# A change to a kernel

A Trainium2 kernel in raw Bass for eight cores. Each change is traced through the code before it is run; then its result is given, and at the end why.

## The inputs

From the reference program:

~~~python
D_MODEL = 1024
BATCH = 1
SEQ = 1024
DEPTH = 1
PLE_DIM = 256
HG_WIDTH = 512
HG_HEADS = 4
HG_DK = HG_WIDTH // HG_HEADS
HG_CHUNK = 64
AT_WIDTH = D_MODEL - HG_WIDTH
AT_HEAD_DIM = 64
AT_Q_HEADS = AT_WIDTH // AT_HEAD_DIM
AT_KV_HEADS = 2
AT_GROUP = AT_Q_HEADS // AT_KV_HEADS
WINDOW = 128
D_FF = 2816
CONV_W = 3
EPS = 1e-6
MASK_VALUE = -1e30
LB_FLOOR = 1e-30
SPLIT_SIZES = [HG_WIDTH, HG_WIDTH, HG_WIDTH, HG_WIDTH, AT_WIDTH,
               AT_KV_HEADS * AT_HEAD_DIM, AT_KV_HEADS * AT_HEAD_DIM]
IN_WIDTH = sum(SPLIT_SIZES)
kernel_name = "hymba_style_hgrn2_swa_sink_convffn_ple"
_drawn_inputs = setup_inputs
def setup_inputs(seed: int = 0) -> dict:
    key = jax.random.key(seed)
    ks = jax.random.split(key, 20)
    f32 = jnp.float32
    nrm = lambda k, shape, s: jax.random.normal(k, shape, f32) * s
    res_scale = (2.0 * DEPTH) ** -0.5
    return {
        "x": nrm(ks[0], (BATCH, SEQ, D_MODEL), 1.0),
        "p": nrm(ks[1], (DEPTH, BATCH, SEQ, PLE_DIM), 1.0),
        "g_mix": 1.0 + nrm(ks[2], (DEPTH, D_MODEL), 0.02),
        "w_in": nrm(ks[3], (DEPTH, D_MODEL, IN_WIDTH), D_MODEL ** -0.5),
        "lb_logits": nrm(ks[4], (DEPTH, HG_WIDTH), 0.1),
        "hg_norm_g": 1.0 + nrm(ks[5], (DEPTH, HG_WIDTH), 0.02),
        "attn_sinks": nrm(ks[6], (DEPTH, AT_Q_HEADS), 0.5),
        "w_out": nrm(ks[7], (DEPTH, D_MODEL, D_MODEL), D_MODEL ** -0.5 * res_scale),
        "g_ffn": 1.0 + nrm(ks[8], (DEPTH, D_MODEL), 0.02),
        "w_up": nrm(ks[9], (DEPTH, D_MODEL, 2 * D_FF), D_MODEL ** -0.5),
        "conv_w": nrm(ks[10], (DEPTH, CONV_W, D_FF), CONV_W ** -0.5),
        "conv_b": nrm(ks[11], (DEPTH, D_FF), 0.01),
        "w_down": nrm(ks[12], (DEPTH, D_FF, D_MODEL), D_FF ** -0.5 * res_scale),
        "g_ple": 1.0 + nrm(ks[13], (DEPTH, D_MODEL), 0.02),
        "w_ple_gate": nrm(ks[14], (DEPTH, D_MODEL, D_MODEL), D_MODEL ** -0.5),
        "w_ple_up": nrm(ks[15], (DEPTH, PLE_DIM, D_MODEL), PLE_DIM ** -0.5 * res_scale),
        "g_final": 1.0 + nrm(ks[16], (D_MODEL,), 0.02),
    }
def setup_inputs(seed=0):
    import zlib
    import numpy as np
    out = dict(_drawn_inputs(seed))
    spreads = {}
    factors = {'g_mix': 8.0,
     'hg_norm_g': 28.605,
     'attn_sinks': 200.0,
     'g_ffn': 5.658,
     'conv_b': 33.57,
     'g_ple': 200.0,
     'g_final': 23.358,
     'w_ple_gate': 9.067}
    for name, (base, spread) in spreads.items():
        noise = np.random.default_rng([zlib.crc32(name.encode()), seed]).standard_normal(out[name].shape)
        drawn = base * np.exp(spread * noise) if base else spread * noise
        out[name] = __import__('jax').numpy.asarray(drawn.astype(out[name].dtype))
    for name, factor in factors.items():
        out[name] = (out[name] * factor).astype(out[name].dtype)
    return out
~~~

## The kernel

This version passes the check below. Parts that the changes do not touch are left out, as marked.

~~~python
from contextlib import ExitStack
import numpy as np
import concourse.bass as bass
import concourse.mybir as mybir
F32 = mybir.dt.float32
F32R = mybir.dt.float32r
BF16 = mybir.dt.bfloat16
U16 = mybir.dt.uint16
ALU = mybir.AluOpType
ACT = mybir.ActivationFunctionType
AX = mybir.AxisListType
NCORES = 8
P = 128
S = 1024
D = 1024
OWN = S // NCORES
HALO = 2
OH = OWN + HALO
KEYS = OWN + P + 2
KT = D // P
NT = S // P
HH = 4
HW = HH * P
QH, KVH, DH = 8, 2, 64
GR = QH // KVH
F = 2816
FT = F // P
PD = 256
PK = PD // P
EPS = 1e-6
MASK_VALUE = -1e30
LB_FLOOR = 1e-30
LEVELS = 7
HALF = 512
G_MIX, G_FFN, G_PLE = 0, KT, 2 * KT
CONV_W = 3 * KT
CONV_B = CONV_W + 3 * FT
LB = CONV_B + FT
HGG = LB + HH
NVEC = HGG + HH
UNIT = 1024
SLOTS = 11
SPLIT_SLOTS = 4
GT_FROM, GT_EVERY = 2, 2
UP_LEAD = 4
GATE_LEAD = 3
EARLY_DOWN = 4
LAST_DOWN = FT - 4
WARM = 8
# ... lines 50 to 64 left out
def gate_tile(i):
    n, odd = divmod(i - GT_FROM, GT_EVERY)
    return n if not odd and 0 <= n < KT else None
UNITS = unit_order()
AT = {u: i for i, u in enumerate(UNITS)}
SPLIT = {u: i for i, u in enumerate([u for u in UNITS if u[0] in "VKZE"] + [("D", i) for i in range(FT)])}
WHOLE = {u: i for i, u in enumerate(u for u in UNITS if u[0] in "QAGOUW")}
def trunk_kernel(nc, srcs, vecs_d, masks_d, level_mask_d, sink_d, sink_halo_d, pT_d, g_final_d, out_d):
    ctx = ExitStack()
    with ctx:
        def sb(scope, name, shape, dt=F32):
            return scope.enter_context(nc.sbuf_tensor(name, shape, dt))
        def sem(name):
            return ctx.enter_context(nc.semaphore(name))
        ident = sb(ctx, "ident", [P, P])
        ident_b = sb(ctx, "ident_b", [P, P], BF16)
        ones = sb(ctx, "ones", [P, P])
# ... lines 82 to 97 left out
        fk_last = sb(ctx, "fk_last", [P, 2, HH])
# ... lines 99 to 112 left out
            v_tok = sb(scope, "v_tok", [P, NT, HW])
# ... lines 114 to 119 left out
        with ExitStack() as scope:
            R = sb(scope, "R", [P, S])
# ... lines 122 to 160 left out
                q_all = sb(inner, "q_all", [P, HH, OH])
                Ql = sb(inner, "Ql", [P, HH, P + 2])
                attT = sb(inner, "attT", [P, HW])
                S2 = sb(inner, "S2", [P, HW])
                S1 = sb(inner, "S1", [P, HW])
                probsT = sb(inner, "probsT", [P, QH, 2 * P + HALO])
                osq = sb(inner, "osq", [P, HH, OH])
                aq_halo = sb(inner, "aq_halo", [P, GR * HALO])
# ... lines 169 to 173 left out
                zg = sb(inner, "zg", [P, HH, OH])
                sg = sb(inner, "sg", [P, HH, OH])
                o_sb = sb(inner, "o_sb", [P, HH, OH])
                o_col = sb(inner, "o_col", [P, 2, HH])
# ... lines 178 to 185 left out
            k_row = sb(scope, "k_row", [1, HW])
            aqT = sb(scope, "aqT", [P, GR, OH])
# ... lines 188 to 201 left out
        B = [ctx.enter_context(nc.psum_tensor(f"B{n}", [P, HALF], F32)) for n in range(8)]
        FIRST = (("V", 0), ("x", 0))
        FIRST_TILES = 2
        def piece(kind, n):
            cut = UNIT // 2 if kind == "V" else FIRST_TILES * P
            return slice(0, cut) if n == 0 else slice(cut, UNIT)
# ... lines 208 to 223 left out
        def slot(unit):
            if unit[0] == "D" and unit[1] < EARLY_DOWN:
                return wd_early[:, unit[1], :]
            return ring[:, AT[unit] % SLOTS, :]
        def arrived(eng, unit):
            if unit not in AT:
                eng.wait_ge(s["early_down_in"], 16 * EARLY_DOWN)
                return
            if unit in FIRST:
                eng.wait_ge(s["first_" + unit[0].lower()], 16)
            eng.wait_ge(slot_in[AT[unit] % SLOTS], 16 * (AT[unit] // SLOTS) + 16)
        def freed(eng, unit):
            kind, n = unit
            if kind == "x":
                eng.wait_ge(s["u_lo"], n + 1)
                eng.wait_ge(s["squared"], n + 1)
                eng.wait_ge(s["x_kept"], n + 1)
            elif unit in SPLIT:
                eng.wait_ge(s["w_lo"], SPLIT[unit] + 1)
            else:
                eng.wait_ge(s["whole_used"], WHOLE[unit] + 1)
        def early_down(sp, ns):
            for n in ns:
                sp.dma_start(slot(("D", n)), srcs["D"][n]).then_inc(s["early_down_in"], 16)
        def gate_weights(sp, ns):
            for n in ns:
                sp.dma_start(gt_raw[:, n, :], srcs["T"][n]).then_inc(s["gate_w_in"], 16)
        def turned(k):
            return B[(6, 7, 3, 0)[k // 2]][:, P * (k % 2):P * (k % 2) + P]
        def parts(unit):
            return sp_hi[:, SPLIT[unit] % SPLIT_SLOTS, :], sp_lo[:, SPLIT[unit] % SPLIT_SLOTS, :]
        def vec(at, n=0):
            return vecs[:, at + n:at + n + 1]
        def halves(n):
            return slice(HALF * n, HALF * n + HALF)
        def pair(n):
            return B[n][:, 0:2 * OH].rearrange("p (a c) -> p a c", a=2)
        def head(j, g):
            return 4 * (j // 2) + 2 * g + j % 2
        def low(t, b):
            return t.rearrange("p (c two r) -> p c two r", two=2, r=b)[:, :, 0, :]
        def high(t, b):
            return t.rearrange("p (c two r) -> p c two r", two=2, r=b)[:, :, 1, :]
        def total(l):
            if l == 0:
                return f_own[:, :, :].rearrange("p a c -> p (a c)")
            at = sum(HW >> m for m in range(1, l))
            return totals[:, at:at + (HW >> l)]
        SCORE_BANK = (6, 7, 1, 0)
        A_BANK, B_BANK = (3, 6, 7), (4, 5, 2)
        OUT_BANK = (6, 7, 4, 5)
        CHUNKS = ((0, 512, 4), (512, 768, 5), (768, 1024, 2))
        STORES = ((0, 320), (320, 640), (640, 1024))
        SETUP_STEPS = 6
        block = ctx.enter_context(nc.Block())
        @block.sync
        def _(sp):
# ... lines 281 to 285 left out
            for i, unit in enumerate(UNITS):
# ... lines 287 to 292 left out
                if unit == ("O", 4):
# ... lines 294 to 298 left out
                    sp.wait_ge(s["scored"], GR)
                    sp.wait_ge(s["halo_out"], 1)
                    gate_weights(sp, (1,))
                elif unit == ("O", 6):
                    sp.wait_ge(s["probs_turned"], GR)
                    sp.wait_ge(s["k_level"], LEVELS - 1)
                    sp.wait_ge(s["q_level"], LEVELS + 1)
                    sp.wait_ge(s["halo_turned"], 1)
                    gate_weights(sp, range(2, 5))
                elif unit == ("O", 7):
                    sp.wait_ge(s["o_ready"], 2)
                    sp.wait_ge(s["attended"], 2)
                    sp.wait_ge(s["o_summed"], 1)
                    early_down(sp, range(2))
                elif unit == ("U", 1):
                    sp.wait_ge(s["y_hg"], 1)
# ... lines 315 to 333 left out
            nc.gpsimd.tensor_copy(ident_b[:, :], ident[:, :]).then_inc(s["setup"], 1)
# ... lines 335 to 356 left out
                nc.gpsimd.tensor_copy(fk_last[:, 1, a:a + 1], Kg[:, P:P + 1]).then_inc(s["own_kept"], 1)
# ... lines 358 to 393 left out
        def _(act):
            act.dma_start(vecs[:, :], vecs_d).then_inc(s["vecs_in"], 16)
            def split_high(unit):
                n = SPLIT[unit]
                arrived(act, unit)
                if n >= SPLIT_SLOTS:
                    act.wait_ge(s["split_used"], n - SPLIT_SLOTS + 1)
                nc.scalar.activation(parts(unit)[0], slot(unit), ACT.Copy).then_inc(s["w_hi"], 1)
# ... lines 402 to 441 left out
            def gates(a):
                act.wait_ge(s["z_ready"], 2 * a + 2)
                if a:
                    act.wait_ge(s["kd_ready"], a)
                    act.wait_ge(s["own_kept"], a)
                nc.scalar.activation(Fg[:, :], Zg[:, :], ACT.Sigmoid).then_inc(s["sig"], 1)
                nc.scalar.activation(Kg[:, :], Zg[:, :], ACT.Sigmoid, scale=-1.0).then_inc(s["sig"], 1)
            def decayed_keys_out(a):
                act.wait_ge(s["kd_turned"], a + 1)
                if a:
                    act.wait_ge(s["state_done"], a)
                nc.scalar.activation(kd_tok[:, 0:HALF], B[0][:, :], ACT.Copy)
                nc.scalar.activation(kd_tok[:, HALF:(NT - 1) * P], B[1][:, 0:(NT - 1) * P - HALF],
                                     ACT.Copy).then_inc(s["kd_out"], 1)
# ... lines 456 to 489 left out
            for h in range(4):
                nc.scalar.activation(probs[:, h, :], probs[:, h, :], ACT.Copy,
                                     scale=sden[:, 4, h:h + 1]).then_inc(s["normed_act"], 1)
            for j in range(0, GR, 2):
                act.wait_ge(s["probs_turned"], j + 1)
                nc.scalar.activation(probsT[:, 2 * j:2 * j + 2, 0:2 * P],
                                     B[SCORE_BANK[j]][:, :].rearrange("p (a c) -> p a c", a=2), ACT.Copy).then_inc(s["probsT_act"], 1)
            act.wait_ge(s["halo_turned"], 1)
            for g in range(KVH):
                own_heads = probsT[:, :, 2 * P:2 * P + HALO].rearrange("p (j g i) t -> p g j i t", g=KVH, i=2)[:, g]
                nc.scalar.activation(own_heads, B[3][:, 400 + 8 * g:408 + 8 * g].rearrange(
                    "p (j i t) -> p j i t", i=2, t=HALO), ACT.Copy)
            nc.scalar.activation(probsT_last[:, :, :].rearrange("p a c -> p (a c)"), B[3][0:1, 416:432],
                                 ACT.Copy).then_inc(s["halo_probsT"], 1)
            for n in range(2):
                act.wait_ge(s["o_ready"], n + 1)
                nc.scalar.activation(osq[:, 2 * n:2 * n + 2, :], pair(4 + n), ACT.Square).then_inc(s["o_squared"], 1)
                nc.scalar.activation(o_sb[:, 2 * n:2 * n + 2, :], pair(4 + n), ACT.Copy).then_inc(s["o_out"], 1)
            for n in range(2):
                act.wait_ge(s["attended"], n + 1)
                nc.scalar.activation(yT[:, HH + 2 * n:HH + 2 * n + 2, :], pair(6 + n), ACT.Copy).then_inc(s["y_att"], 1)
            for n in range(2):
                c = slice(0, 3) if n == 0 else slice(3, HH)
                act.wait_ge(s["zg_ready"], n + 1)
                nc.scalar.activation(sg[:, c, :], zg[:, c, :], ACT.Sigmoid).then_inc(s["sig_g"], 1)
            act.wait_ge(s["split_used"], SPLIT[("E", PK - 1)] + 1)
            for half in range(2):
                nc.scalar.activation(embed[:, halves(half)], B[half][:, :], ACT.Copy).then_inc(s["embed_out"], 1)
            act.dma_start(g_final[:, :], g_final_d.to_broadcast([P, D])).then_inc(s["gain_in"], 16)
            for n in range(KT):
# ... lines 520 to 527 left out
            def gate_high(n):
                act.wait_ge(s["gate_w_in"], 16 * KT)
                act.wait_ge(s["w_lo"], SPLIT[("D", min(n, EARLY_DOWN - 1))] + 1)
                nc.scalar.activation(gt_hi[:, n, :], gt_raw[:, n, :], ACT.Copy).then_inc(s["gate_w_hi"], 1)
# ... lines 532 to 568 left out
        def _(pe):
# ... lines 570 to 620 left out
            def forget(a, within=None):
                n = 4 + 2 * (a % 2)
                if a >= 2:
                    pe.wait_ge(s["z_ready"], 2 * a - 2)
                else:
                    pe.wait_ge(s["v_out_act"], n // 2 + 1)
                    pe.wait_ge(s["v_out_dve"], n // 2 + 1)
                project(("Z", a), [B[n][:, :], B[n + 1][:, :]], [halves(0), halves(1)],
                        within).then_inc(s["split_used"], 1)
            def turn_decayed_keys(a):
                pe.wait_ge(s["kd_ready"], a + 1)
                if a:
                    pe.wait_ge(s["kd_out"], a)
                else:
                    pe.wait_ge(s["keys_out"], 2)
                for t in range(NT - 1):
                    tr = nc.tensor.transpose(B[t // 4][:, P * (t % 4):P * (t % 4) + P],
                                             Zg[:, P * (t + 1):P * (t + 2)], ident[:, :])
                tr.then_inc(s["kd_turned"], 1)
            def state(a):
                pe.wait_ge(s["kd_out"], a + 1)
                for t in range(NT - 1):
                    mm = nc.tensor.matmul(B[2][:, P * a:P * a + P], kd_tok[:, P * t:P * t + P],
                                          v_tok[:, t + 1, P * a:P * a + P], start=(t == 0), stop=(t == NT - 2))
                mm.then_inc(s["state_done"], 1)
            def spread_rstd():
                for half in range(2):
                    pe.wait_ge(s["diag_ready"], half + 1)
                    nc.tensor.matmul(B[2 + half][:, :], ones_r[:, :], dg_hi[:, halves(half)], start=True, stop=False)
                    nc.tensor.matmul(B[2 + half][:, :], ones_r[:, :], dg_lo[:, halves(half)], start=False,
                                     stop=True).then_inc(s["spread"], 1)
# ... lines 652 to 660 left out
            def whole(unit, dst, rhs, ks=range(KT)):
                arrived(pe, unit)
                w = slot(unit)
                for k in ks:
                    mm = nc.tensor.matmul(dst, w[:, P * k:P * k + P], rhs(k), start=(k == 0), stop=(k == KT - 1))
                if k == KT - 1:
                    mm.then_inc(s["whole_used"], 1)
            def own(k):
                return u_own[:, k, :]
# ... lines 670 to 674 left out
                    state(HH - 2)
            turn_decayed_keys(HH - 1)
            pe.wait_ge(s["z_ready"], 2 * HH)
            for n in range(GR):
                whole(("A", n), pair(6 + n // 2)[:, n % 2, :], own)
                if n == 0:
                    state(HH - 1)
                    pe.wait_ge(s["own_kept"], HH)
                    pe.wait_ge(s["av_out"], 1)
                    for a in range(HH):
                        tr = nc.tensor.transpose(B[3][0:1, P * a:P * a + P], fk_last[:, 1, a:a + 1], ident[:, :])
                    tr.then_inc(s["krow_turned"], 1)
            pe.wait_ge(s["krow_out"], 1)
            for a in range(HH):
                c = slice(P * a, P * a + P)
                mm = nc.tensor.matmul(B[3][:, c], k_row[0:1, c], v_tok[0:1, 1, c], start=True, stop=True)
            mm.then_inc(s["rank_one"], 1)
            pe.wait_ge(s["aq_out"], 2)
            pe.wait_ge(s["masks_ready"], 1)
            pe.wait_ge(s["setup"], SETUP_STEPS)
            def score_pair(j):
                if j == 1:
                    pe.wait_ge(s["kd_out"], HH)
                for n in (2 * j, 2 * j + 1):
                    nc.tensor.matmul(B[SCORE_BANK[n]][:, :].rearrange("p (i k) -> p i k", i=2), ident_b[:, :],
                                     masks_b[:, 0:2 * P].unsqueeze(1).to_broadcast([P, 2, 2 * P]), start=True, stop=False)
                for i in range(2):
                    for n in (2 * j, 2 * j + 1):
                        g = n % KVH
                        rows = slice(DH * g, DH * g + DH)
                        mm = nc.tensor.matmul(B[SCORE_BANK[n]][:, 2 * P * i:2 * P * i + 2 * P],
                                              aqT[rows, 2 * j + i, 0:P], akT[rows, 0:2 * P], start=False, stop=(i == 1))
                        if i:
                            mm.then_inc(s["scored"], 1)
            def halo_score(g):
                pe.wait_ge(s["halo_out"], 1)
                pe.wait_ge(s["state_last"], 1)
                if g:
                    pe.wait_ge(s["halo_scored"], g)
                rows = slice(DH * g, DH * g + DH)
                dst = B[3][0:8, (P + 1) * g:(P + 1) * g + P + 1]
                nc.tensor.matmul(dst, aq_halo[rows, :], akT[rows, P:2 * P + 1], start=True, stop=False)
                mm = nc.tensor.matmul(dst, ident_b[0:8, 0:8], masks_b[0:8, 2 * P:3 * P + 1], start=False, stop=True)
                mm.then_inc(s["halo_scored"], 1)
            def level(l):
                bank = 4 + (l + 1) % 2
                if l < 0:
                    pe.wait_ge(s["q_ready"], 2)
                    pe.wait_ge(s["own_kept"], HH)
                else:
                    pe.wait_ge(s["q_level"], l + 1)
                    if l:
                        pe.wait_ge(s["k_level"], l)
                        pe.wait_ge(s["picked"], l)
                for a in range(HH):
                    if l < 0:
                        mm = nc.tensor.matmul(B[bank][:, P * a:P * a + P], k_own[:, a, :], q_all[:, a, 0:P],
                                              start=True, stop=True)
                    else:
                        b = 1 << l
                        mm = nc.tensor.matmul(B[bank][:, 64 * a:64 * a + 64].rearrange("p (c r) -> p c r", r=b),
                                              k_own[:, a, :], low(Ql[:, a, 0:P], b), start=True, stop=True)
                mm.then_inc(s["level_product"], 1)
            def output_gate(n, ks=range(KT)):
                if n == 0:
                    pe.wait_ge(s["state_out"], 1)
                whole(("G", n), B[2][:, OH * n:OH * n + OH] if n < 3 else B[3][:, 0:OH], own, ks)
            def turn_probs(j):
                pe.wait_ge(s["normed_act" if j < 2 else "normed"], 2 * j + 2 if j < 2 else 1)
                for i in range(2):
                    for t in range(2):
                        tr = nc.tensor.transpose(B[SCORE_BANK[j]][:, P * (2 * i + t):P * (2 * i + t) + P],
                                                 probs[:, 2 * j + i, P * t:P * t + P], ident[:, :])
                tr.then_inc(s["probs_turned"], 1)
            level(-1)
            score_pair(0)
            level(0)
            score_pair(1)
            level(1)
            output_gate(0, range(KT // 2))
            level(2)
            output_gate(0, range(KT // 2, KT))
            halo_score(0)
            level(3)
            halo_score(1)
            output_gate(1)
            level(4)
            output_gate(2, range(KT // 2))
            turn_probs(0)
            turn_probs(1)
            level(5)
            turn_probs(2)
            turn_probs(3)
            level(6)
            output_gate(2, range(KT // 2, KT))
            pe.wait_ge(s["halo_normed"], 1)
            for g in range(KVH):
                nc.tensor.transpose(B[3][:, 400 + 8 * g:408 + 8 * g], probs_halo[:, g, 0:P], ident[0:8, 0:8])
                tr = nc.tensor.transpose(B[3][0:1, 416 + 8 * g:424 + 8 * g], probs_halo[:, g, P:P + 1], ident[0:8, 0:8])
            tr.then_inc(s["halo_turned"], 1)
            pe.wait_ge(s["picked"], LEVELS + 1)
            pe.wait_ge(s["q_level"], LEVELS + 1)
            for a in range(HH):
                c = slice(P * a, P * a + P)
                dst = pair(4 + a // 2)[:, a % 2, :]
                nc.tensor.matmul(dst[:, 0:P + 1], S1[:, c], Ql[:, a, 0:P + 1], start=True, stop=False)
                nc.tensor.matmul(dst[:, 0:P], v_tok[:, 0, c], attT[:, c], start=False, stop=True)
                mm = nc.tensor.matmul(dst[:, P + 1:OH], S2[:, c], q_all[:, a, P + 1:OH], start=True, stop=True)
                if a % 2:
                    mm.then_inc(s["o_ready"], 1)
            for n in range(2):
                pe.wait_ge(s["probsT_act"], n + 1)
                pe.wait_ge(s["probsT_dve"], n + 1)
                if n == 0:
                    pe.wait_ge(s["halo_probsT"], 1)
                for i in range(2):
                    for g in range(KVH):
                        rows = slice(DH * g, DH * g + DH)
# ... lines 793 to 801 left out
                                          probsT_last[:, g, 4 * n:4 * n + 4].rearrange("p (i t) -> p i t", t=HALO),
                                          start=False, stop=True)
                mm.then_inc(s["attended"], 1)
            pe.wait_ge(s["zg_ready"], 1)
            for a in range(HH):
                pe.wait_ge(s["o_squared"], a // 2 + 1)
                nc.tensor.matmul(B[2][:, a:a + 1], osq[:, a, 0:P], ones[:, 0:1], start=True, stop=True)
                mm = nc.tensor.matmul(B[2][0:HALO, HH + a:HH + a + 1], osq[:, a, P:OH], ones[:, 0:1], start=True, stop=True)
            mm.then_inc(s["o_summed"], 1)
            output_gate(HH - 1)
            pe.wait_ge(s["probsT_act"], 2)
            pe.wait_ge(s["probsT_dve"], 2)
            pe.wait_ge(s["p_lo"], 1)
            for k in range(PK):
                n = SPLIT[("E", k)]
# ... lines 817 to 830 left out
            def out_part(n, ks):
                for k in ks:
                    mm = nc.tensor.matmul(B[OUT_BANK[n % 4]][:, 0:OH], slot(("O", n))[:, P * k:P * k + P], yT[:, k, :],
                                          start=(k == HH), stop=(k == HH - 1))
                return mm
# ... lines 836 to 863 left out
            def up_b(i):
                unit = ("W", i)
                if i >= 3:
                    pe.wait_ge(s["g_ready"], i - 2)
                elif i == 2:
                    pe.wait_ge(s["R2_ready"], 1)
                else:
                    pe.wait_ge(s["h1_ready"], KT)
                whole(unit, B[B_BANK[i % 3]][:, 0:P], lambda k: u2[:, k, 0:P])
            def turn_h1():
                pe.wait_ge(s["embed_out"], 2)
                for n in range(KT):
                    tr = nc.tensor.transpose(B[n // 4][:, P * (n % 4):P * (n % 4) + P], h1[:, n, 0:P], ident[:, :])
                    if n % 4 == 3:
                        tr.then_inc(s["h1_turned"], 1)
# ... lines 879 to 918 left out
            def turn_h2(n):
                if n == 0:
                    pe.wait_ge(s["g_ready"], FT)
                pe.wait_ge(s["h2_ready"], n + 1)
                for k in (2 * n, 2 * n + 1):
                    tr = nc.tensor.transpose(turned(k), h2[:, P * k:P * k + P], ident[:, :])
                tr.then_inc(s["u3_turned"], 1)
# ... lines 926 to 952 left out
        def _(dve):
            def split_low(unit):
                n = SPLIT[unit]
                dve.wait_ge(s["w_hi"], n + 1)
                hi, lo = parts(unit)
                nc.vector.tensor_tensor(lo, slot(unit), hi.bitcast(F32), ALU.subtract).then_inc(s["w_lo"], 1)
# ... lines 959 to 993 left out
            nc.vector.tensor_copy(masks_b[:, :], masks[:, :]).then_inc(s["masks_ready"], 1)
# ... lines 995 to 1057 left out
            def over_heads(heads):
                return R[:, 0:OH].unsqueeze(1).to_broadcast([P, heads, OH])
            for n in range(2):
                c = slice(2 * n, 2 * n + 2)
                dve.wait_ge(s["whole_used"], WHOLE[("Q", 2 * n + 1)] + 1)
                nc.vector.tensor_tensor(zq[:, c, :], pair(4 + n), over_heads(2), ALU.mult).then_inc(s["zq_ready"], 1)
            for n in range(2):
                c = slice(2 * n, 2 * n + 2)
                dve.wait_ge(s["sig_q"], n + 1)
                nc.vector.tensor_tensor(q_all[:, c, :], zq[:, c, :], sgq[:, c, :], ALU.mult).then_inc(s["q_ready"], 1)
            dve.wait_ge(s["q_ready"], 2)
            dve.wait_ge(s["own_kept"], HH)
            nc.vector.tensor_copy(Ql[:, :, P:P + 1], q_all[:, :, P:P + 1])
            nc.vector.tensor_tensor(Ql[:, :, 0:P], q_all[:, :, 0:P], f_own[:, :, :],
                                    ALU.mult).then_inc(s["q_level"], 1)
            for n in range(2):
                dve.wait_ge(s["whole_used"], WHOLE[("A", 2 * n + 1)] + 1)
                nc.vector.tensor_tensor(aqT[:, 2 * n:2 * n + 2, :], pair(6 + n), over_heads(2),
                                        ALU.mult).then_inc(s["aq_out"], 1)
            dve.wait_ge(s["aq_out"], 2)
            nc.vector.tensor_copy(aq_halo[:, :].rearrange("p (j t) -> p j t", t=HALO),
                                  aqT[:, :, P:OH]).then_inc(s["halo_out"], 1)
            dve.wait_ge(s["state_out"], 1)
            dve.wait_ge(s["rank_one"], 1)
            for a in range(HH):
                c = slice(P * a, P * a + P)
                st = nc.vector.scalar_tensor_tensor(out=S1[:, c], in0=S2[:, c], scalar=fk_last[:, 0, a:a + 1],
                                                    in1=B[3][:, c], op0=ALU.mult, op1=ALU.add)
            st.then_inc(s["state_last"], 1)
            def next_level(l):
                b = 1 << l
                dve.wait_ge(s["level_product"], l + 2)
                dve.wait_ge(s["q_level"], l + 1)
                if l:
                    dve.wait_ge(s["total_ready"], l)
                t = total(l).rearrange("p (c two) -> p c two", two=2)
                later = Ql[:, :, 0:P].rearrange("p a (c two r) -> p a c two r", two=2, r=b)[:, :, :, 0, :]
                block_total = total(l).rearrange("p (a c two) -> p a c two", a=HH, two=2)[:, :, :, 1]
                nc.vector.tensor_tensor(later, later, block_total.unsqueeze(3).to_broadcast([P, HH, P // (2 * b), b]),
                                        ALU.mult).then_inc(s["q_level"], 1)
                if l < LEVELS - 1:
                    nc.vector.tensor_tensor(total(l + 1), t[:, :, 0], t[:, :, 1], ALU.mult).then_inc(s["total_ready"], 1)
            def pick(l):
                dve.wait_ge(s["level_product"], l + 2)
                bank = B[4 + (l + 1) % 2]
                if l < 0:
                    dve.wait_ge(s["att_zero"], 1)
                    dve.wait_ge(s["masks_in"], 32)
                    nc.vector.copy_predicated(attT[:, :].rearrange("p (a t) -> p a t", t=P),
                                              ident_b[:, :].bitcast(U16).unsqueeze(1).to_broadcast([P, HH, P]),
                                              bank[:, :].rearrange("p (a t) -> p a t", t=P)).then_inc(s["picked"], 1)
                    return
                b = 1 << l
                dve.wait_ge(s["picked"], l + 1)
                nc.vector.copy_predicated(low(attT[:, :], b),
                                          level_mask[:, 128 * l:128 * l + 128].bitcast(U16).rearrange("p (c r) -> p c r", r=b),
                                          bank[:, 0:256].rearrange("p (c r) -> p c r", r=b)).then_inc(s["picked"], 1)
            def row_max(j):
                dve.wait_ge(s["scored"], j + 1)
                nc.vector.tensor_reduce(smax[:, 0, KVH * j:KVH * j + KVH],
                                        B[SCORE_BANK[j]][:, :].rearrange("p (g k) -> p g k", g=KVH), AX.X,
                                        ALU.max).then_inc(s["max_step"], 1)
            def max_out(m, den, sinks, before, done):
                nc.vector.scalar_tensor_tensor(out=m[:, 1, :], in0=m[:, 0, :], scalar=DH ** -0.5, in1=sinks[:, :],
                                               op0=ALU.mult, op1=ALU.max).then_inc(s["max_step"], 1)
                dve.wait_ge(s["max_step"], before + 1)
                nc.vector.tensor_tensor(den[:, 1, :], sinks[:, :], m[:, 1, :], ALU.subtract)
                nc.vector.tensor_scalar(m[:, 2, :], m[:, 1, :], -1.0, None, ALU.mult).then_inc(s[done], 1)
            pick(-1)
            row_max(0)
            next_level(0)
            pick(0)
            row_max(1)
            next_level(1)
            pick(1)
            row_max(2)
            row_max(3)
            dve.wait_ge(s["sink_in"], 32)
            dve.wait_ge(s["max_step"], GR)
            max_out(smax, sden, sink, GR, "max_ready")
            next_level(2)
            pick(2)
            dve.wait_ge(s["halo_scored"], KVH)
            nc.vector.tensor_reduce(hmax[:, 0, :], B[3][0:8, 0:2 * (P + 1)].rearrange("p (g k) -> p g k", g=KVH), AX.X,
                                    ALU.max).then_inc(s["max_step"], 1)
            dve.wait_ge(s["max_step"], GR + 2)
            max_out(hmax, hden, sink_halo, GR + 2, "halo_max")
            next_level(3)
            pick(3)
            def denominators(den, before):
                nc.vector.tensor_tensor(den[:, 3, :], den[:, 0, :], den[:, 2, :], ALU.add).then_inc(s["den_step"], 1)
                dve.wait_ge(s["den_step"], before + 1)
                nc.vector.reciprocal(den[:, 4, :], den[:, 3, :]).then_inc(s["den_step"], 1)
                dve.wait_ge(s["den_step"], before + 2)
# ... lines 1152 to 1154 left out
            nc.vector.tensor_tensor(probs[:, 4:8, :], probs[:, 4:8, :],
                                    sden[:, 4, 4:8].unsqueeze(2).to_broadcast([P, 4, 2 * P]),
                                    ALU.mult).then_inc(s["normed"], 1)
            next_level(4)
            pick(4)
            dve.wait_ge(s["halo_exped"], 2)
            dve.wait_ge(s["halo_sink_exped"], 1)
            denominators(hden, 2)
            nc.vector.tensor_tensor(probs_halo[:, :, :], probs_halo[:, :, :],
                                    hden[:, 4, :].unsqueeze(2).to_broadcast([8, KVH, P + 1]),
                                    ALU.mult).then_inc(s["halo_normed"], 1)
            next_level(5)
            pick(5)
            next_level(6)
            pick(6)
            for j in range(1, GR, 2):
                dve.wait_ge(s["probs_turned"], j + 1)
                nc.vector.tensor_copy(probsT[:, 2 * j:2 * j + 2, 0:2 * P],
                                      B[SCORE_BANK[j]][:, :].rearrange("p (a c) -> p a c", a=2)).then_inc(s["probsT_dve"], 1)
            dve.wait_ge(s["p_hi"], 1)
            nc.vector.tensor_tensor(pT_lo[:, :, :], pT[:, :, :], pT_hi[:, :, :].bitcast(F32),
                                    ALU.subtract).then_inc(s["p_lo"], 1)
            def gate_scaled(n):
                c = slice(0, 3) if n == 0 else slice(3, HH)
                src = B[2][:, 0:3 * OH].rearrange("p (a c) -> p a c", c=OH) if n == 0 else B[3][:, 0:OH].unsqueeze(1)
                dve.wait_ge(s["whole_used"], WHOLE[("G", HH - 1 if n else HH - 2)] + 1)
                nc.vector.tensor_tensor(zg[:, c, :], src, over_heads(1 if n else 3), ALU.mult).then_inc(s["zg_ready"], 1)
            gate_scaled(0)
            nc.vector.memset(o_col[:, 1, :], 1.0).then_inc(s["o_mean"], 1)
            for k in range(PK):
                split_low(("E", k))
            dve.wait_ge(s["o_summed"], 1)
            dve.wait_ge(s["o_mean"], 1)
            nc.vector.tensor_scalar(o_col[:, 0, :], B[2][:, 0:HH], 1.0 / P, EPS, ALU.mult, ALU.add)
            nc.vector.tensor_scalar(o_col[0:HALO, 1, :], B[2][0:HALO, HH:2 * HH], 1.0 / P, EPS, ALU.mult,
                                    ALU.add).then_inc(s["o_mean"], 1)
            gate_scaled(1)
            dve.wait_ge(s["o_rstd"], 1)
# ... lines 1193 to 1266 left out
            def h2_part(n):
                c = slice(2 * P * n, 2 * P * n + 2 * P)
                at = 2 * P * (n % 2)
                dve.wait_ge(s["down_done"], n // 2 + 1)
                nc.vector.scalar_tensor_tensor(out=h2[:, c], in0=B[n // 2][:, at:at + 2 * P], scalar=col2[:, 0:1], in1=h2[:, c],
                                               op0=ALU.mult, op1=ALU.add).then_inc(s["h2_ready"], 1)
            def u3_low(k):
                dve.wait_ge(s["u3_hi"], 2 * (k // 2) + 2)
                nc.vector.scalar_tensor_tensor(out=ul3[:, k, :], in0=turned(k), scalar=vec(G_PLE, k),
                                               in1=uh3[:, k, :].bitcast(F32), op0=ALU.mult,
                                               op1=ALU.subtract).then_inc(s["u3_lo"], 1)
# ... lines 1278 to 1305 left out
def level_picks():
    key, picks = np.arange(P)[:, None], []
    for l in range(LEVELS):
        b = 1 << l
        block = np.tile(np.repeat(np.arange(64 // b), b), HH)[None, :]
        picks.append((key >= 2 * b * block + b) & (key < 2 * b * block + 2 * b))
    return np.where(np.concatenate(picks, 1), 0x3F80, 0).astype(np.uint16).view(np.float32)
def tiles_of_columns(w):
    d, n = w.shape
    return np.ascontiguousarray(w.reshape(d // P, P, n // P, P).transpose(2, 1, 0, 3)).reshape(n // P, P, d)
def columns(v):
    return v.reshape(-1, P).T
def kernel(x, p, g_mix, w_in, lb_logits, hg_norm_g, attn_sinks, w_out, g_ffn, w_up, conv_w, conv_b, w_down, g_ple,
# ... lines 1319 to 1346 left out
    for core in range(NCORES):
# ... lines 1348 to 1359 left out
    def dram(name):
        a = in_maps[0][name]
        return nc.dram_tensor(f"{name}_in", a.shape, F32, kind="ExternalInput").ap()
    srcs = {name: dram(f"w_{name}") for name in ["x", *shared]}
    out = nc.dram_tensor("out", (P, D), F32, kind="ExternalOutput").ap()
# ... lines 1365 to 1369 left out
~~~

## The check

Each version is built for the chip and then run in the instruction-level simulator with its race detector on. The run must end, and the outputs must be finite and agree with the reference within bounds. A version can fail by a data race, a semaphore race, a deadlock, NaN or inf, wrong values, a read of memory that it has not written, or a refusal by the build. The simulator fills memory that was never written with NaN and refuses most reads of bytes that still belong to an earlier tile.

## Change 1, to the kernel above

~~~diff
--- before.py
+++ after.py
@@ -269,7 +269,8 @@
                 return f_own[:, :, :].rearrange("p a c -> p (a c)")
             at = sum(HW >> m for m in range(1, l))
             return totals[:, at:at + (HW >> l)]
-        SCORE_BANK = (6, 7, 1, 0)
+        SCORE_BANK = (1, 0, 6, 7)
+        O_SUMS = 440
         A_BANK, B_BANK = (3, 6, 7), (4, 5, 2)
         OUT_BANK = (6, 7, 4, 5)
         CHUNKS = ((0, 512, 4), (512, 768, 5), (768, 1024, 2))
@@ -308,7 +309,7 @@
                 elif unit == ("O", 7):
                     sp.wait_ge(s["o_ready"], 2)
                     sp.wait_ge(s["attended"], 2)
-                    sp.wait_ge(s["o_summed"], 1)
+                    sp.wait_ge(s["o_summed"], 2)
                     early_down(sp, range(2))
                 elif unit == ("U", 1):
                     sp.wait_ge(s["y_hg"], 1)
@@ -490,6 +491,10 @@
             for h in range(4):
                 nc.scalar.activation(probs[:, h, :], probs[:, h, :], ACT.Copy,
                                      scale=sden[:, 4, h:h + 1]).then_inc(s["normed_act"], 1)
+            for n in range(2):
+                act.wait_ge(s["o_ready"], n + 1)
+                nc.scalar.activation(osq[:, 2 * n:2 * n + 2, :], pair(4 + n), ACT.Square).then_inc(s["o_squared"], 1)
+                nc.scalar.activation(o_sb[:, 2 * n:2 * n + 2, :], pair(4 + n), ACT.Copy).then_inc(s["o_out"], 1)
             for j in range(0, GR, 2):
                 act.wait_ge(s["probs_turned"], j + 1)
                 nc.scalar.activation(probsT[:, 2 * j:2 * j + 2, 0:2 * P],
@@ -501,10 +506,6 @@
                     "p (j i t) -> p j i t", i=2, t=HALO), ACT.Copy)
             nc.scalar.activation(probsT_last[:, :, :].rearrange("p a c -> p (a c)"), B[3][0:1, 416:432],
                                  ACT.Copy).then_inc(s["halo_probsT"], 1)
-            for n in range(2):
-                act.wait_ge(s["o_ready"], n + 1)
-                nc.scalar.activation(osq[:, 2 * n:2 * n + 2, :], pair(4 + n), ACT.Square).then_inc(s["o_squared"], 1)
-                nc.scalar.activation(o_sb[:, 2 * n:2 * n + 2, :], pair(4 + n), ACT.Copy).then_inc(s["o_out"], 1)
             for n in range(2):
                 act.wait_ge(s["attended"], n + 1)
                 nc.scalar.activation(yT[:, HH + 2 * n:HH + 2 * n + 2, :], pair(6 + n), ACT.Copy).then_inc(s["y_att"], 1)
@@ -675,25 +676,25 @@
                     state(HH - 2)
             turn_decayed_keys(HH - 1)
             pe.wait_ge(s["z_ready"], 2 * HH)
-            for n in range(GR):
+            def attention_queries(n):
                 whole(("A", n), pair(6 + n // 2)[:, n % 2, :], own)
-                if n == 0:
-                    state(HH - 1)
-                    pe.wait_ge(s["own_kept"], HH)
-                    pe.wait_ge(s["av_out"], 1)
-                    for a in range(HH):
-                        tr = nc.tensor.transpose(B[3][0:1, P * a:P * a + P], fk_last[:, 1, a:a + 1], ident[:, :])
-                    tr.then_inc(s["krow_turned"], 1)
-            pe.wait_ge(s["krow_out"], 1)
-            for a in range(HH):
-                c = slice(P * a, P * a + P)
-                mm = nc.tensor.matmul(B[3][:, c], k_row[0:1, c], v_tok[0:1, 1, c], start=True, stop=True)
-            mm.then_inc(s["rank_one"], 1)
-            pe.wait_ge(s["aq_out"], 2)
-            pe.wait_ge(s["masks_ready"], 1)
-            pe.wait_ge(s["setup"], SETUP_STEPS)
+            def turn_last_keys():
+                pe.wait_ge(s["own_kept"], HH)
+                pe.wait_ge(s["av_out"], 1)
+                for a in range(HH):
+                    tr = nc.tensor.transpose(B[3][0:1, P * a:P * a + P], fk_last[:, 1, a:a + 1], ident[:, :])
+                tr.then_inc(s["krow_turned"], 1)
+            def rank_one():
+                pe.wait_ge(s["krow_out"], 1)
+                for a in range(HH):
+                    c = slice(P * a, P * a + P)
+                    mm = nc.tensor.matmul(B[3][:, c], k_row[0:1, c], v_tok[0:1, 1, c], start=True, stop=True)
+                mm.then_inc(s["rank_one"], 1)
             def score_pair(j):
-                if j == 1:
+                pe.wait_ge(s["aq_out"], j + 1)
+                if j == 0:
+                    pe.wait_ge(s["masks_ready"], 1)
+                    pe.wait_ge(s["setup"], SETUP_STEPS)
                     pe.wait_ge(s["kd_out"], HH)
                 for n in (2 * j, 2 * j + 1):
                     nc.tensor.matmul(B[SCORE_BANK[n]][:, :].rearrange("p (i k) -> p i k", i=2), ident_b[:, :],
@@ -746,46 +747,63 @@
                         tr = nc.tensor.transpose(B[SCORE_BANK[j]][:, P * (2 * i + t):P * (2 * i + t) + P],
                                                  probs[:, 2 * j + i, P * t:P * t + P], ident[:, :])
                 tr.then_inc(s["probs_turned"], 1)
+            def recurrence_out():
+                pe.wait_ge(s["picked"], LEVELS + 1)
+                pe.wait_ge(s["q_level"], LEVELS + 1)
+                pe.wait_ge(s["state_last"], 1)
+                for a in range(HH):
+                    c = slice(P * a, P * a + P)
+                    dst = pair(4 + a // 2)[:, a % 2, :]
+                    nc.tensor.matmul(dst[:, 0:P + 1], S1[:, c], Ql[:, a, 0:P + 1], start=True, stop=False)
+                    nc.tensor.matmul(dst[:, 0:P], v_tok[:, 0, c], attT[:, c], start=False, stop=True)
+                    mm = nc.tensor.matmul(dst[:, P + 1:OH], S2[:, c], q_all[:, a, P + 1:OH], start=True, stop=True)
+                    if a % 2:
+                        mm.then_inc(s["o_ready"], 1)
+            def sum_squares(n):
+                pe.wait_ge(s["o_squared"], n + 1)
+                for a in (2 * n, 2 * n + 1):
+                    nc.tensor.matmul(B[3][:, O_SUMS + a:O_SUMS + a + 1], osq[:, a, 0:P], ones[:, 0:1], start=True, stop=True)
+                    mm = nc.tensor.matmul(B[3][0:HALO, O_SUMS + HH + a:O_SUMS + HH + a + 1], osq[:, a, P:OH],
+                                          ones[:, 0:1], start=True, stop=True)
+                mm.then_inc(s["o_summed"], 1)
+            attention_queries(0)
             level(-1)
+            state(HH - 1)
+            turn_last_keys()
+            level(0)
+            attention_queries(1)
+            level(1)
+            attention_queries(2)
+            level(2)
             score_pair(0)
-            level(0)
+            rank_one()
+            level(3)
+            attention_queries(3)
+            level(4)
             score_pair(1)
-            level(1)
-            output_gate(0, range(KT // 2))
-            level(2)
-            output_gate(0, range(KT // 2, KT))
+            level(5)
             halo_score(0)
-            level(3)
+            output_gate(0)
+            level(6)
             halo_score(1)
             output_gate(1)
-            level(4)
-            output_gate(2, range(KT // 2))
+            recurrence_out()
+            output_gate(2)
             turn_probs(0)
             turn_probs(1)
-            level(5)
+            sum_squares(0)
+            sum_squares(1)
             turn_probs(2)
             turn_probs(3)
-            level(6)
-            output_gate(2, range(KT // 2, KT))
             pe.wait_ge(s["halo_normed"], 1)
             for g in range(KVH):
                 nc.tensor.transpose(B[3][:, 400 + 8 * g:408 + 8 * g], probs_halo[:, g, 0:P], ident[0:8, 0:8])
                 tr = nc.tensor.transpose(B[3][0:1, 416 + 8 * g:424 + 8 * g], probs_halo[:, g, P:P + 1], ident[0:8, 0:8])
             tr.then_inc(s["halo_turned"], 1)
-            pe.wait_ge(s["picked"], LEVELS + 1)
-            pe.wait_ge(s["q_level"], LEVELS + 1)
-            for a in range(HH):
-                c = slice(P * a, P * a + P)
-                dst = pair(4 + a // 2)[:, a % 2, :]
-                nc.tensor.matmul(dst[:, 0:P + 1], S1[:, c], Ql[:, a, 0:P + 1], start=True, stop=False)
-                nc.tensor.matmul(dst[:, 0:P], v_tok[:, 0, c], attT[:, c], start=False, stop=True)
-                mm = nc.tensor.matmul(dst[:, P + 1:OH], S2[:, c], q_all[:, a, P + 1:OH], start=True, stop=True)
-                if a % 2:
-                    mm.then_inc(s["o_ready"], 1)
             for n in range(2):
-                pe.wait_ge(s["probsT_act"], n + 1)
-                pe.wait_ge(s["probsT_dve"], n + 1)
                 if n == 0:
+                    pe.wait_ge(s["probsT_act"], 2)
+                    pe.wait_ge(s["probsT_dve"], 2)
                     pe.wait_ge(s["halo_probsT"], 1)
                 for i in range(2):
                     for g in range(KVH):
@@ -802,15 +820,7 @@
                                           probsT_last[:, g, 4 * n:4 * n + 4].rearrange("p (i t) -> p i t", t=HALO),
                                           start=False, stop=True)
                 mm.then_inc(s["attended"], 1)
-            pe.wait_ge(s["zg_ready"], 1)
-            for a in range(HH):
-                pe.wait_ge(s["o_squared"], a // 2 + 1)
-                nc.tensor.matmul(B[2][:, a:a + 1], osq[:, a, 0:P], ones[:, 0:1], start=True, stop=True)
-                mm = nc.tensor.matmul(B[2][0:HALO, HH + a:HH + a + 1], osq[:, a, P:OH], ones[:, 0:1], start=True, stop=True)
-            mm.then_inc(s["o_summed"], 1)
             output_gate(HH - 1)
-            pe.wait_ge(s["probsT_act"], 2)
-            pe.wait_ge(s["probsT_dve"], 2)
             pe.wait_ge(s["p_lo"], 1)
             for k in range(PK):
                 n = SPLIT[("E", k)]
@@ -1070,33 +1080,37 @@
             nc.vector.tensor_copy(Ql[:, :, P:P + 1], q_all[:, :, P:P + 1])
             nc.vector.tensor_tensor(Ql[:, :, 0:P], q_all[:, :, 0:P], f_own[:, :, :],
                                     ALU.mult).then_inc(s["q_level"], 1)
-            for n in range(2):
+            def attention_queries_out(n):
                 dve.wait_ge(s["whole_used"], WHOLE[("A", 2 * n + 1)] + 1)
                 nc.vector.tensor_tensor(aqT[:, 2 * n:2 * n + 2, :], pair(6 + n), over_heads(2),
                                         ALU.mult).then_inc(s["aq_out"], 1)
-            dve.wait_ge(s["aq_out"], 2)
-            nc.vector.tensor_copy(aq_halo[:, :].rearrange("p (j t) -> p j t", t=HALO),
-                                  aqT[:, :, P:OH]).then_inc(s["halo_out"], 1)
-            dve.wait_ge(s["state_out"], 1)
-            dve.wait_ge(s["rank_one"], 1)
-            for a in range(HH):
-                c = slice(P * a, P * a + P)
-                st = nc.vector.scalar_tensor_tensor(out=S1[:, c], in0=S2[:, c], scalar=fk_last[:, 0, a:a + 1],
-                                                    in1=B[3][:, c], op0=ALU.mult, op1=ALU.add)
-            st.then_inc(s["state_last"], 1)
+            def halo_queries():
+                dve.wait_ge(s["aq_out"], 2)
+                nc.vector.tensor_copy(aq_halo[:, :].rearrange("p (j t) -> p j t", t=HALO),
+                                      aqT[:, :, P:OH]).then_inc(s["halo_out"], 1)
+            def last_state():
+                dve.wait_ge(s["state_out"], 1)
+                dve.wait_ge(s["rank_one"], 1)
+                for a in range(HH):
+                    c = slice(P * a, P * a + P)
+                    st = nc.vector.scalar_tensor_tensor(out=S1[:, c], in0=S2[:, c], scalar=fk_last[:, 0, a:a + 1],
+                                                        in1=B[3][:, c], op0=ALU.mult, op1=ALU.add)
+                st.then_inc(s["state_last"], 1)
+            def block_totals(l):
+                if l:
+                    dve.wait_ge(s["total_ready"], l)
+                t = total(l).rearrange("p (c two) -> p c two", two=2)
+                nc.vector.tensor_tensor(total(l + 1), t[:, :, 0], t[:, :, 1], ALU.mult).then_inc(s["total_ready"], 1)
             def next_level(l):
                 b = 1 << l
                 dve.wait_ge(s["level_product"], l + 2)
                 dve.wait_ge(s["q_level"], l + 1)
                 if l:
                     dve.wait_ge(s["total_ready"], l)
-                t = total(l).rearrange("p (c two) -> p c two", two=2)
                 later = Ql[:, :, 0:P].rearrange("p a (c two r) -> p a c two r", two=2, r=b)[:, :, :, 0, :]
                 block_total = total(l).rearrange("p (a c two) -> p a c two", a=HH, two=2)[:, :, :, 1]
                 nc.vector.tensor_tensor(later, later, block_total.unsqueeze(3).to_broadcast([P, HH, P // (2 * b), b]),
                                         ALU.mult).then_inc(s["q_level"], 1)
-                if l < LEVELS - 1:
-                    nc.vector.tensor_tensor(total(l + 1), t[:, :, 0], t[:, :, 1], ALU.mult).then_inc(s["total_ready"], 1)
             def pick(l):
                 dve.wait_ge(s["level_product"], l + 2)
                 bank = B[4 + (l + 1) % 2]
@@ -1123,27 +1137,41 @@
                 dve.wait_ge(s["max_step"], before + 1)
                 nc.vector.tensor_tensor(den[:, 1, :], sinks[:, :], m[:, 1, :], ALU.subtract)
                 nc.vector.tensor_scalar(m[:, 2, :], m[:, 1, :], -1.0, None, ALU.mult).then_inc(s[done], 1)
+            block_totals(0)
             pick(-1)
-            row_max(0)
+            block_totals(1)
+            for l in range(2, LEVELS - 1):
+                block_totals(l)
             next_level(0)
             pick(0)
-            row_max(1)
+            attention_queries_out(0)
             next_level(1)
             pick(1)
+            next_level(2)
+            pick(2)
+            row_max(0)
+            row_max(1)
+            next_level(3)
+            pick(3)
+            last_state()
+            attention_queries_out(1)
+            halo_queries()
+            next_level(4)
+            pick(4)
             row_max(2)
             row_max(3)
             dve.wait_ge(s["sink_in"], 32)
             dve.wait_ge(s["max_step"], GR)
             max_out(smax, sden, sink, GR, "max_ready")
-            next_level(2)
-            pick(2)
+            next_level(5)
+            pick(5)
+            next_level(6)
+            pick(6)
             dve.wait_ge(s["halo_scored"], KVH)
             nc.vector.tensor_reduce(hmax[:, 0, :], B[3][0:8, 0:2 * (P + 1)].rearrange("p (g k) -> p g k", g=KVH), AX.X,
                                     ALU.max).then_inc(s["max_step"], 1)
             dve.wait_ge(s["max_step"], GR + 2)
             max_out(hmax, hden, sink_halo, GR + 2, "halo_max")
-            next_level(3)
-            pick(3)
             def denominators(den, before):
                 nc.vector.tensor_tensor(den[:, 3, :], den[:, 0, :], den[:, 2, :], ALU.add).then_inc(s["den_step"], 1)
                 dve.wait_ge(s["den_step"], before + 1)
@@ -1155,18 +1183,12 @@
             nc.vector.tensor_tensor(probs[:, 4:8, :], probs[:, 4:8, :],
                                     sden[:, 4, 4:8].unsqueeze(2).to_broadcast([P, 4, 2 * P]),
                                     ALU.mult).then_inc(s["normed"], 1)
-            next_level(4)
-            pick(4)
             dve.wait_ge(s["halo_exped"], 2)
             dve.wait_ge(s["halo_sink_exped"], 1)
             denominators(hden, 2)
             nc.vector.tensor_tensor(probs_halo[:, :, :], probs_halo[:, :, :],
                                     hden[:, 4, :].unsqueeze(2).to_broadcast([8, KVH, P + 1]),
                                     ALU.mult).then_inc(s["halo_normed"], 1)
-            next_level(5)
-            pick(5)
-            next_level(6)
-            pick(6)
             for j in range(1, GR, 2):
                 dve.wait_ge(s["probs_turned"], j + 1)
                 nc.vector.tensor_copy(probsT[:, 2 * j:2 * j + 2, 0:2 * P],
@@ -1183,10 +1205,10 @@
             nc.vector.memset(o_col[:, 1, :], 1.0).then_inc(s["o_mean"], 1)
             for k in range(PK):
                 split_low(("E", k))
-            dve.wait_ge(s["o_summed"], 1)
+            dve.wait_ge(s["o_summed"], 2)
             dve.wait_ge(s["o_mean"], 1)
-            nc.vector.tensor_scalar(o_col[:, 0, :], B[2][:, 0:HH], 1.0 / P, EPS, ALU.mult, ALU.add)
-            nc.vector.tensor_scalar(o_col[0:HALO, 1, :], B[2][0:HALO, HH:2 * HH], 1.0 / P, EPS, ALU.mult,
+            nc.vector.tensor_scalar(o_col[:, 0, :], B[3][:, O_SUMS:O_SUMS + HH], 1.0 / P, EPS, ALU.mult, ALU.add)
+            nc.vector.tensor_scalar(o_col[0:HALO, 1, :], B[3][0:HALO, O_SUMS + HH:O_SUMS + 2 * HH], 1.0 / P, EPS, ALU.mult,
                                     ALU.add).then_inc(s["o_mean"], 1)
             gate_scaled(1)
             dve.wait_ge(s["o_rstd"], 1)
~~~

### Trace

1. The hunks in order.
 - `SCORE_BANK` becomes (1, 0, 6, 7); `O_SUMS = 440` is new.
 - SP at `("O", 7)` waits `o_summed` 2 instead of 1.
 - ACT: the `osq`/`o_sb` loop over `pair(4)`, `pair(5)` moves ahead of the `probsT` copies.
 - PE: the query loop becomes functions (banks 6, 7, 2, 3). `score_pair` waits `aq_out` j+1, and at j = 0 `kd_out` 4.
 - PE: levels, queries, scores, rank one, gates and recurrence are interleaved anew. The sums of squares move from bank 2 to `B[3][:, 440:448]`, with two increments.
 - PE: the `attended` loop takes both `probsT` waits at n = 0; the later copies of those waits and the `zg_ready` wait go.
 - DVE: functions replace straight code, `block_totals` leaves `next_level`, picks are reordered, and `o_col` reads bank 3.

2. Do the new score banks collide? Pair 0 writes B[1], B[0]. ACT reads these in `decayed_keys_out`, and `pe.wait_ge(s["kd_out"], HH)` at j = 0 covers the fourth trip. Pair 1 writes B[6], B[7], where queries 0-3 were. DVE reads them in `attention_queries_out(0)` and `(1)`, and `aq_out` 2 covers both. Row maxima use the same tuple. The exponentials are in left-out lines, so their use of the tuple is not visible.

3. Can the level chain stall? `level(-1)` needs `q_ready` 2; `level(l)` needs `q_level` l+1, `k_level` l, `picked` l.
 - First trips: `Ql` gives `q_level` 1. `block_totals(0)` needs only `f_own`, behind `own_kept`. `pick(-1)` needs `level_product` 1, `next_level(0)` needs 2, and PE gives these before A1.
 - Middle: `attention_queries_out(0)` needs A1, which PE issues before `level(1)`. `next_level(2)` needs `level_product` 4, then `row_max(0)` needs `score_pair(0)`, which needs only `aq_out` 1. `next_level(3)` needs `level(3)`, behind `rank_one` and `krow_out`. `last_state` needs `rank_one`; `attention_queries_out(1)` needs A3, before `level(4)`. `level(4)` needs `q_level` 5, given by `next_level(3)` before `last_state`.
 - Last: `level(6)` needs `q_level` 7 from `next_level(5)` and `picked` 6 (picks -1 to 4). `recurrence_out` needs 8 of each; DVE gives both without PE work after `level(6)`.
 The printed waits hold no cycle. The ACT order of `sig_q` against `state_out` and `krow_out` lies in left-out lines, so whether `level(-1)` before `state(HH - 1)` suits ACT cannot be seen.

4. Are `totals` safe when all are computed early? Offsets for l = 1..6 are 0, 256, 384, 448, 480, 496, each range its own. Each `block_totals(l)` for l ≥ 1 waits `total_ready` l, and `next_level(l)` waits it again. Nothing overwrites. The declaration of `totals` is left out, so aliasing cannot be examined.

5. Are banks 4 and 5 ordered? `level(l)` reuses the bank of `level(l-2)`, whose pick is the l-th, hence `picked` l. `recurrence_out` waits `picked` 8. `o_ready` rises after a = 1 (bank 4) and a = 3 (bank 5), so ACT reads bank 4 while PE writes bank 5. Separate banks, closed.

6. Bank 3 early on. `turn_last_keys` waits `av_out`; `rank_one` waits `krow_out`; DVE reads it in `last_state`; `halo_score` waits `state_last` 1. Does `sum_squares(0)` meet the halo maximum or exponential in bank 3? `sum_squares` waits `o_squared`, an ACT increment that follows the `normed_act` loop. ACT must have done the halo exponential earlier: DVE needs `halo_exped` 2 for `halo_normed`, which PE needs before `halo_turned`, which the next printed ACT work needs. That exponential waits on `halo_max`, after the DVE maximum. The Trainium skill states ACT is strict FIFO, and the increment is at completion. Closed.

7. Ring order and freeing. Consumption stays A0-A3, G0-G3, then E, so `whole_used` indices still match. `("O", 4)` waits `scored` 4 and `halo_out` 1; PE has issued `rank_one` and `state(HH - 1)` before pair 1, and matmuls complete in order. `("O", 7)` waits both `o_summed` increments, so `osq` has been read.

8. `probs` turns. `turn_probs(0)` waits `normed_act` 2, `(1)` waits 4, `(2)` and `(3)` `normed` 1. ACT's moved `osq` loop waits `o_ready`, given by `recurrence_out` before any turn. Banks 6, 7 are overwritten by the attention sums after `probsT_act` 2 and `probsT_dve` 2. Embedding into B[0], B[1] follows the same waits. Closed.

9. Who touches bank 3 after `sum_squares`? PE transposes into columns 400 to 431, ACT reads those, then `output_gate(HH - 1)` writes `B[3][:, 0:OH]`, columns 0 to 129. DVE reads `B[3][:, O_SUMS:O_SUMS + HH]` and rows 0-1 of 444 to 447. Does anything order that read with the gate matmuls?
 - DVE: `probsT_dve` copies, `pT_lo`, `gate_scaled(0)`, memset, two `split_low`, then `wait_ge(s["o_summed"], 2)` and the read, announced by `o_mean`.
 - PE from `sum_squares(1)`: `halo_normed`, `probsT_act` 2, `probsT_dve` 2, `halo_probsT` 1, then `arrived` of G3. `probsT_dve` 2 stops short of the `o_col` read, and no PE wait here names `o_mean` or a later increment.
 - `gate_scaled(1)`, which waits for G3, comes after the read on DVE, so it orders nothing before it.
 The read and the write are unordered. Bytes differ (440-447 against 0-129), but the bank and all quadrants are shared.

10. Does that matter when the columns are disjoint? The Trainium skill's PSUM page says TensorE writes and VectorE reads on one bank and quadrant at once raise `PSUM_COLLISION`, including at disjoint columns, and that guarding must be by bank and quadrant. `first_mm` clears only bits, so the stored sums are not lost by it. Earlier the sums lay in bank 2 while G3 went to bank 3, so this pair did not exist. The same read is also unordered with the halo transposes and with ACT's read of columns 400-431.

11. Is an overlap likely in time? PE must finish turns 2, 3, the halo transposes and the attention matmuls, then runs eight gate matmuls. DVE meanwhile runs a copy, `pT_lo`, `gate_scaled(0)` and two splits before its read. These two paths leave from the same `probsT_dve` 2 and are of comparable length, so either order is possible.

12. Weighing. Level chain, score banks, totals, ring and `probs` close on printed waits. The moved sums in bank 3 do not: the `o_col` read has no order against the G3 matmuls. What remains uncertain is left-out ACT order and whether disjoint columns in one bank are reported. The forecast is a data race by PSUM bank conflict on B[3].

Verdict before the run: it fails with a data race (chance of passing: 27 in 100).

### Result

The version failed with a data race.

~~~text
PsumBankConflict: PSUM bank conflict (core 0): DVE READ(B3) and the earlier Activation READ(B3) both use PSUM bank 3, partitions 0-31, and nothing orders them: the earlier instruction is Activation instruction #87 and engine DVE is only synchronized with Activation instructions through #81.
Prior Instruction I-605 : ACT Activation out=[dt.float32@probsT_last_set:[[16, 1], [1, 16]]] in=[dt.float32@B3_set+416:[[512, 1], [1, 16]], 0, 1, 0] func=ActivationFunctionType.Copy  update:S[halo_probsT]++1
Current Instruction I-2873 : DVE TensorScalarPtr wait:S[o_mean]>=1 out=[dt.float32@o_col_set:[[8, 128], [1, 4]]] in=[dt.float32@B3_set+440:[[512, 128], [1, 4]], 0.0078125, 0.000001] op0=AluOpType.mult reverse0=False op1=AluOpType.add reverse1=False apply_transpose=False is_tensor_scalar_addr=False is_scalar_tensor_tensor=False is_tensor_tensor_scan=False negate_second_output=False 
~~~

## Trying a fix

Step 9 already names it: DVE's `o_col` read at `B3_set+440` is unordered with Activation #87, which reads `B3_set+416` and raises `halo_probsT`; DVE knows Activation only through #81. Step 9's second unordered pair, this read against the G3 matmuls, needs its own wait.

~~~diff
--- before.py
+++ after.py
@@ -821,4 +821,5 @@
                                           start=False, stop=True)
                 mm.then_inc(s["attended"], 1)
+            pe.wait_ge(s["o_mean"], 2)
             output_gate(HH - 1)
             pe.wait_ge(s["p_lo"], 1)
@@ -1207,4 +1208,5 @@
                 split_low(("E", k))
             dve.wait_ge(s["o_summed"], 2)
+            dve.wait_ge(s["halo_probsT"], 1)
             dve.wait_ge(s["o_mean"], 1)
             nc.vector.tensor_scalar(o_col[:, 0, :], B[3][:, O_SUMS:O_SUMS + HH], 1.0 / P, EPS, ALU.mult, ALU.add)
~~~

`halo_probsT` 1 puts the read behind ACT's copies and, through `halo_turned`, the transposes; `o_mean` 2 (memset, then second scalar) puts G3 behind it. The new risk is a deadlock: DVE needs `p_hi` and both E halves first. ACT likely issues these in left-out lines before `normed_act`, hence without G3. The `o_mean` wait also covers `gate_scaled(0)` in bank 2. Later left-out bank users remain a moderate risk. Chance of passing: 87 in 100.

The patched version passed the check.

The run passed, so the printed waits close the reported pair; no chip ran it, and neither wait was tested alone. It is a cure that keeps bank 3 and the early sums, but G3 gives up its overlap with DVE's splits and `o_col` reads. The try's "Step 9 already names it" is false: step 10 names ACT's read, and step 9 names only the G3 pair. That ACT issues `p_hi` and the E halves earlier was a guess at left-out lines.

## Why change 1 failed

The rule is the message's, and the Trainium skill's PSUM page agrees: ScalarE and VectorE reads of one bank and quadrant must be ordered, because they collide if they run at once, even at disjoint columns. Before the change ACT squared after `halo_probsT`, so `o_summed` covered that copy, and the sums lay in `B[2]`. The change squares before the `probsT` and halo copies, so `o_summed` 2 reaches only the second `Square`. Counted back from the message's #87, through three halo copies, two `probsT` copies and the second `o_sb` copy, that `Square` is #81, where the message says that DVE's knowledge ends. By that page, if the two reads overlapped in time the chip would raise `PSUM_COLLISION` and mostly return wrong data (not run).

The trace in hindsight. The forecast was right. Step 9 found that nothing ordered the `o_col` read in bank 3 with the G3 matmuls; step 10 named the reported partner, "ACT's read of columns 400-431", though step 12 put the G3 matmuls first. The patched version keeps the sums in bank 3 and orders both pairs, and the halo transposes too, through `halo_probsT`.

False: step 3, "needs only `aq_out` 1": `score_pair(0)` also waits `masks_ready`, `setup` and `kd_out` 4. Step 6, "the next printed ACT work needs" `halo_turned`: after the `osq` loop come the `probsT` copies, waiting `probs_turned`. Step 11, "leave from the same `probsT_dve` 2": turns 2 and 3 and the halo transposes precede that wait.

Step 11's timing was a guess; steps 2, 3 and 4 met left-out lines. The result settles step 12's doubt on disjoint columns.

To carry over. When a result moves to another PSUM bank and its producer moves earlier on its engine, check every access to that bank by bank and quadrant, reads by the other engine included, against the semaphores the reader really waits on.
